# A change to a kernel

A Trainium2 kernel in Tile for eight cores. Each change is traced through the code before it is run; then its result is given, and at the end why.

## The inputs

From the reference program:

~~~python
D_MODEL = 1024
BATCH = 1
SEQ = 256
DEPTH = 1
DEC_BATCH = 1
DEC_SEQ = 512
PAST_LEN = 128
D_REC = 512
N_REC_HEADS = 8
REC_HEAD = D_REC // N_REC_HEADS
CONV_W = 4
CONV_LEFT = 2
LRU_C = 8.0
D_SGU = 512
N_SGU_HEADS = 8
SGU_HEAD = D_SGU // N_SGU_HEADS
CHUNK = 128
D_MIX = D_REC + D_SGU
D_IN = 2 * D_REC + 2 * D_SGU
N_GROUPS = 4
N_EXP_PER_GROUP = 4
N_EXPERTS = N_GROUPS * N_EXP_PER_GROUP
TOP_K = 2
D_EXPERT = 512
D_PLE = 256
EPS = 1e-6
kernel_name = "hymba_style_rglru_sgu_hiermoe_encoder"
~~~

The reference program's inputs, by name, type and shape, before any split over the cores:

~~~text
x_prompt: bfloat16 [1, 256, 1024]
x_sample: bfloat16 [1, 512, 1024]
p_prompt: bfloat16 [1, 1, 256, 256]
p_sample: bfloat16 [1, 1, 512, 256]
g_mix: bfloat16 [1, 1024]
w_in: bfloat16 [1, 1024, 2048]
conv_w: bfloat16 [1, 4, 512]
conv_b: bfloat16 [1, 512]
lru_w_a: bfloat16 [1, 2, 8, 64, 64]
lru_b_a: bfloat16 [1, 2, 512]
lru_w_x: bfloat16 [1, 2, 8, 64, 64]
lru_b_x: bfloat16 [1, 2, 512]
lru_lambda: bfloat16 [1, 2, 512]
sgu_ln_g: bfloat16 [1, 512]
sgu_ln_b: bfloat16 [1, 512]
sgu_w_s: bfloat16 [1, 8, 128, 128]
sgu_b_s: bfloat16 [1, 8, 128]
g_rec_out: bfloat16 [1, 512]
g_sgu_out: bfloat16 [1, 512]
w_out: bfloat16 [1, 1024, 1024]
g_ffn: bfloat16 [1, 1024]
w_router_group: bfloat16 [1, 1024, 4]
b_router_group: bfloat16 [1, 4]
w_router_expert: bfloat16 [1, 1024, 16]
b_router_expert: bfloat16 [1, 16]
w_exp_gate: bfloat16 [1, 16, 1024, 512]
w_exp_up: bfloat16 [1, 16, 1024, 512]
w_exp_down: bfloat16 [1, 16, 512, 1024]
g_ple: bfloat16 [1, 1024]
w_ple_gate: bfloat16 [1, 1024, 1024]
w_ple_proj: bfloat16 [1, 256, 1024]
g_final: bfloat16 [1024]
~~~

## The kernel

This version passes the check below. Lines that stand in the diff are not repeated here, as marked.

~~~python
import concourse.bass as bass
import concourse.tile as tile
from concourse import mybir
from concourse.masks import make_identity
F32 = mybir.dt.float32
BF = mybir.dt.bfloat16
ALU = mybir.AluOpType
AF = mybir.ActivationFunctionType
AX = mybir.AxisListType
GROUPS = [list(range(8))]
EPS = 1e-6
W = 28
HW = W // 2
NS = 8 * W
def input_shard_spec():
    c8 = ("core_a", "core_b", "hbm")
    return {
        "p_prompt": (None, None, c8, None),
        "p_sample": (None, None, c8, None),
        "conv_w": (None, None, c8),
        "conv_b": (None, c8),
        "lru_w_a": (None, None, c8, None, None),
        "lru_b_a": (None, None, c8),
        "lru_w_x": (None, None, c8, None, None),
        "lru_b_x": (None, None, c8),
        "lru_lambda": (None, None, c8),
        "sgu_ln_g": (None, c8),
        "sgu_ln_b": (None, c8),
        "sgu_w_s": (None, c8, None, None),
        "sgu_b_s": (None, c8, None),
# ... lines 31 to 48 stand in the diff
        tc.add_manual_dep(later.ins, earlier.ins.name,
                          mybir.DependencyInfo(mybir.DependencyClass.Sync, mybir.DependencyReason.DATA))
# ... lines 51 to 104 stand in the diff
        for hf in range(2):
            nc.sync.dma_start(wout[s_ * 64:s_ * 64 + 64, hf * 4:hf * 4 + 4], wo_v[s_][:, hf * 4:hf * 4 + 4])
# ... lines 107 to 128 stand in the diff
    wproj = T("wproj", [128, 2, 1024], BF)
    wple = T("wple", [128, 8, 1024], BF)
    def load_expert(dst, src, e, parts=2, after=None):
        v = ins[src][0, bass.ds(pid * 2 + e, 1)].rearrange("o (k p) n -> p (o k) n", p=128)
        n = v.shape[1] // parts
        for i in range(parts):
# ... lines 135 to 236 stand in the diff
        cc.wait_inc(cc.sems[0], 16, acquire=[st_all[:]])
    seqs = ((0, 256, 2), (256, 512, 260))
    xc = T("xc", [128, 768], BF)
    tr = T("tr", [128, 768])
    ti = T("ti", [128, 768])
    av = T("av", [128, 768])
# ... lines 243 to 285 stand in the diff
    nc.vector.tensor_tensor(var[:], sts[:, 6:12], var[:], ALU.subtract)
# ... lines 287 to 305 stand in the diff
        cc.wait_inc(cc.sems[0], 16, acquire=[mg[:]])
    gcf = T("gcf", [128, 8])
    nc.vector.tensor_copy(gcf[:], gcat[:])
    for r in range(8):
# ... lines 310 to 317 stand in the diff
        nc.tensor.matmul(pss[:], msq[:, r, :], bind[:], start=r == 0, stop=r == 7)
    sm = T("sm", [96, 2])
    nc.vector.tensor_scalar(sm[:], pss[:], 1.0 / 512, EPS, ALU.mult, ALU.add)
    s2 = T("s2", [96, 2])
    nc.gpsimd.tensor_tensor(s2[:], sm[:], mhalf[0:96, 0:2], ALU.pow)
    h = T("h", [96, 1024])
# ... lines 324 to 344 stand in the diff
        nc.vector.tensor_scalar(m[:], m[:], 1.0 / 1024, EPS, ALU.mult, ALU.add)
        r = T("r" + nm, [96, 1])
        nc.gpsimd.tensor_tensor(r[:], m[:], mhalf[0:96, 0:1], ALU.pow)
        return r
    r1 = rms(sq1, "f")
    pl = ps([96, 20])
    for k in range(8):
        nc.tensor.matmul(pl[:], hgT[:, k, :], wr[:, k, :], start=k == 0, stop=k == 7)
    lg = T("lg", [96, 20])
    nc.vector.scalar_tensor_tensor(lg[:], pl[:], r1[:], br[:], ALU.mult, ALU.add)
    gm = T("gm", [96, 2])
    nc.vector.tensor_reduce(gm[:, 0:1], lg[:, 0:4], AX.X, ALU.max)
    pen = T("pen", [96, 4])
    nc.vector.tensor_scalar(pen[:], lg[:, 0:4], gm[:, 0:1], -1e30, ALU.is_lt, ALU.mult)
    le = T("le", [96, 16])
    nc.vector.tensor_tensor(le[:].rearrange("p (g e) -> p g e", g=4), lg[:, 4:20].rearrange("p (g e) -> p g e", g=4),
                            pen[:].unsqueeze(2).to_broadcast([96, 4, 4]), ALU.add)
    m8 = T("m8", [96, 8])
    nc.vector.max(m8[:], le[:])
    mask = T("mask", [96, 16], BF)
    nc.vector.tensor_scalar(mask[:], le[:], m8[:, 1:2], None, ALU.is_ge)
    ppos = ps([96, 16])
    nc.tensor.matmul(ppos[:], utri[:], mask[:], start=True, stop=True)
    posm = T("posm", [96, 8, 2], BF)
    nc.vector.scalar_tensor_tensor(posm[:].rearrange("p d e -> p (d e)"), ppos[:], 1.0, mask[:], ALU.add, ALU.mult)
    t = T("t", [96, 1024], BF)
    nc.scalar.mul(t[:], hg[:], r1[:])
    P = T("P", [96, 2, 8, W], BF)
    for e in range(2):
        nc.vector.tensor_tensor(P[:, e], iota1[:].unsqueeze(1).to_broadcast([96, 8, W]),
                                posm[:, :, e:e + 1].to_broadcast([96, 8, W]), ALU.is_equal)
    xr = []
    for e in range(2):
        xs = T("xs%d" % e, [128, 8, 8, W], BF)
        for kk in range(4):
            pg = ps([128, 2, 8, W])
            for k in range(2):
                nc.tensor.matmul(pg[:, k].rearrange("p d w -> p (d w)"), t[:, (2 * kk + k) * 128:(2 * kk + k + 1) * 128],
                                 P[:, e].rearrange("p d w -> p (d w)"), start=True, stop=True)
            ev = nc.vector.tensor_copy if kk % 2 else nc.scalar.copy
            ev(xs[:, :, 2 * kk:2 * kk + 2, :].rearrange("p d k w -> p k d w"), pg[:])
        xe = T("xr%d" % e, [128, 8, 8, W], BF)
        with tc.collective(replica_groups=GROUPS, shared_outs=[xe[:]], sems=1) as cc:
            cc.remote_dma_broadcast_einops(xe[:].rearrange("p r k w -> p r (k w)"), xs[:].rearrange("p r k w -> p r (k w)"),
                                           remote_sem=cc.sems[0], rearrange="R P S F -> S P R F")
            cc.wait_inc(cc.sems[0], 16, acquire=[xe[:]])
        xr.append(xe)
    nc.vector.tensor_scalar(gm[:, 1:2], gm[:, 0:1], -1.0, None, ALU.mult)
    nm1 = T("nm1", [96, 1])
    nc.vector.tensor_scalar(nm1[:], m8[:, 0:1], -1.0, None, ALU.mult)
    ge = T("ge", [96, 4])
    gs = T("gs", [96, 1])
    nc.scalar.activation(ge[:], lg[:, 0:4], AF.Exp, bias=gm[:, 1:2], accum_out=gs[:])
    ex = T("ex", [96, 16])
    nc.scalar.activation(ex[:], le[:], AF.Exp, bias=nm1[:])
    sx = T("sx", [96, 16])
    es = T("es", [96, 1])
    nc.vector.scalar_tensor_tensor(sx[:], le[:], m8[:, 1:2], ex[:], ALU.is_ge, ALU.mult, accum_out=es[:])
    den = T("den", [96, 1])
    nc.vector.tensor_tensor(den[:], es[:], gs[:], ALU.mult)
    nc.vector.reciprocal(den[:], den[:])
    gate = T("gate", [96, 8, 2], BF)
    nc.vector.tensor_scalar(gate[:].rearrange("p r e -> p (r e)"), sx[:], den[:], None, ALU.mult)
    Pg = T("Pg", [96, 2, 2, 8, HW], BF)
    PTg = T("PTg", [8 * HW, 4, 96], BF)
    ptg = ps([8 * HW, 4, 96], BF)
    for e in range(2):
        for a in range(2):
            nc.vector.tensor_tensor(Pg[:, e, a], P[:, e, :, a * HW:(a + 1) * HW], gate[:, :, e:e + 1].to_broadcast([96, 8, HW]), ALU.mult)
            nc.tensor.transpose(ptg[:, 2 * e + a, :], Pg[:, e, a].rearrange("p d b -> p (d b)"), ident[0:96, 0:96])
    nc.vector.tensor_copy(PTg[:], ptg[:])
    pT = T("pT", [128, 2, 96], BF)
    ppt = ps([128, 2, 96], BF)
    for k in range(2):
        nc.tensor.transpose(ppt[:, k, :], p_sb[:, k * 128:(k + 1) * 128], ident[0:96, 0:96])
    nc.scalar.copy(pT[:], ppt[:])
    proj = T("proj", [96, 1024])
    for n in range(2):
        pj = ps([96, 512])
        for k in range(2):
            nc.tensor.matmul(pj[:], pT[:, k, :], wproj[:, k, n * 512:(n + 1) * 512], start=k == 0, stop=k == 1)
        nc.scalar.mul(proj[:, n * 512:(n + 1) * 512], pj[:], 0.5)
    sgs = st.enter_context(tc.sbuf_pool(name="sgs", bufs=3))
    hT = T("hT", [128, 2, 4, NS], BF)
    z = []
    for e in range(2):
        xv = xr[e][:].rearrange("p r k (a b) -> p k a r b", a=2)
        for m in range(4):
            pgu = ps([128, 2, NS])
            ms_ = slice(m * 128, (m + 1) * 128)
            for j, w in enumerate((w1, w3)):
                for k in range(8):
# ... lines 437 to 442 stand in the diff
                dep(nc.sync.dma_start(gple[:], ins["g_ple"][0:1, :].to_broadcast([96, 1024])), mm)
                dep(nc.sync.dma_start(gfin[:], ins["g_final"].rearrange("(o n) -> o n", o=1).to_broadcast([96, 1024])), mm)
            sg = sgs.tile([128, NS], BF, name="sg")
            nc.scalar.activation(sg[:], pgu[:, 0, :], AF.Silu)
            nc.vector.tensor_tensor(hT[:, e, m, :], sg[:], pgu[:, 1, :], ALU.mult)
        y = T("y%d" % e, [8 * HW, 2, 1024], BF)
        for a in range(2):
            for n in range(2):
                py = ps([8 * HW, 512])
                for m in range(4):
                    nc.tensor.matmul(py[:], hT[:, e, m, a * 8 * HW:(a + 1) * 8 * HW], w2[:, e, m, n * 512:(n + 1) * 512],
                                     start=m == 0, stop=m == 3)
                ev = nc.vector.tensor_copy if n else nc.scalar.copy
                ev(y[:, a, n * 512:(n + 1) * 512], py[:])
        ze = T("z%d" % e, [8 * HW, 2, 1024], BF)
        with tc.collective(replica_groups=GROUPS, shared_outs=[ze[:]], sems=1) as cc:
            cc.remote_dma_broadcast_einops(ze[:].rearrange("p a f -> p (a f)"), y[:].rearrange("p a f -> p (a f)"),
                                           remote_sem=cc.sems[0], rearrange="R (S w) f -> S (R w) f")
            cc.wait_inc(cc.sems[0], 16, acquire=[ze[:]])
        z.append(ze)
    h2 = T("h2", [96, 1024])
    t2 = T("t2", [96, 1024], BF)
    t2T = T("t2T", [128, 8, 96], BF)
    sq2 = T("sq2", [96, 2])
    pc0 = [ps([96, 512]) for n in range(2)]
    for e in range(2):
        for n in range(2):
            ns = slice(n * 512, (n + 1) * 512)
            for a in range(2):
                nc.tensor.matmul(pc0[n][:], PTg[:, 2 * e + a, :], z[e][:, a, ns], start=(e == 0 and a == 0), stop=(e == 1 and a == 1))
    for n in range(2):
        ns = slice(n * 512, (n + 1) * 512)
        nc.vector.tensor_tensor(h2[:, ns], h[:, ns], pc0[n][:], ALU.add)
        nc.vector.tensor_tensor(t2[:, ns], h2[:, ns], gple[:, ns], ALU.mult)
        nc.scalar.activation(junkA[0:96, ns], h2[:, ns], AF.Square, accum_out=sq2[:, n:n + 1])
        pt = ps([128, 4, 96], BF)
        for k in range(4):
            nc.tensor.transpose(pt[:, k, :], t2[:, n * 512 + k * 128:n * 512 + (k + 1) * 128], ident[0:96, 0:96])
        nc.scalar.copy(t2T[:, 4 * n:4 * n + 4, :], pt[:])
    r2 = rms(sq2, "p")
    r2h = T("r2h", [96, 1])
    nc.vector.tensor_scalar(r2h[:], r2[:], 0.5, None, ALU.mult)
    th = T("th", [96, 1024])
    sq3 = T("sq3", [96, 4])
    for n in range(4):
        ns = slice(n * 256, (n + 1) * 256)
        pq = ps([96, 256])
        for k in range(8):
            nc.tensor.matmul(pq[:], t2T[:, k, :], wple[:, k, ns], start=k == 0, stop=k == 7)
        nc.scalar.activation(th[:, ns], pq[:], AF.Tanh, scale=r2h[:])
        nc.vector.scalar_tensor_tensor(th[:, ns], th[:, ns], 1.0, proj[:, ns], ALU.add, ALU.mult)
        nc.vector.tensor_tensor(h2[:, ns], h2[:, ns], th[:, ns], ALU.add)
        nc.scalar.activation(junkA[0:96, ns], h2[:, ns], AF.Square, accum_out=sq3[:, n:n + 1])
    r3 = rms(sq3, "o")
    fin = T("fin", [96, 2, 512], BF)
    fin_all = T("fin_all", [96, 2, 8, 512], BF)
    for n in range(2):
        ns = slice(n * 512, (n + 1) * 512)
        nc.vector.scalar_tensor_tensor(fin[:, n], h2[:, ns], r3[:], gfin[:, ns], ALU.mult, ALU.mult)
        with tc.collective(replica_groups=GROUPS, shared_outs=[fin_all[:, n]], sems=1) as cc:
            cc.remote_dma_broadcast_einops(fin_all[:, n], fin[:, n], remote_sem=cc.sems[0], repeat="R p f -> S p R f")
            cc.wait_inc(cc.sems[0], 16, acquire=[fin_all[:, n]])
        nc.sync.dma_start(outs[0][0].rearrange("(r p) d -> p r d", p=32)[:, :, ns], fin_all[0:32, n])
        nc.scalar.dma_start(outs[1][0].rearrange("(r p) d -> p r d", p=64)[:, :, ns], fin_all[32:96, n])
~~~

## The check

Each version is built for the chip and then run in the instruction-level simulator with its race detector on. The run must end, and the outputs must be finite and agree with the reference within bounds. A version can fail by a data race, a semaphore race, a deadlock, NaN or inf, wrong values, a read of memory that it has not written, or a refusal by the build. The simulator fills memory that was never written with NaN and refuses most reads of bytes that still belong to an earlier tile. Tile gives a tile its slot at its first write; tiles of one tag take their slots in the order in which the code first writes them, while other ready work may be reordered; a deadlock over slots is found when the kernel is built.

## Change 1, to the kernel above

~~~diff
--- before.py
+++ after.py
@@ -31,18 +31,18 @@
     }
 def kernel(tc, ins, outs):
     nc = tc.nc
-    pid = nc.partition_id()
     from contextlib import ExitStack
     with ExitStack() as st:
-        body(nc, tc, pid, ins, outs, st)
-def body(nc, tc, pid, ins, outs, st):
+        body(nc, tc, ins, outs, st)
+def body(nc, tc, ins, outs, st):
     sb = st.enter_context(tc.sbuf_pool(name="sb", bufs=1))
-    pp = st.enter_context(tc.psum_pool(name="ps", bufs=8))
+    pp = st.enter_context(tc.psum_pool(name="ps", bufs=7))
+    pq1 = st.enter_context(tc.psum_pool(name="psb", bufs=1))
     def ps(shape, dt=F32):
         return pp.tile(shape, dt, name="bank")
-    shared = {"x_sb": "A", "fin_all": "A", "xT": "B", "z0": "B", "z1": "c1b", "zz1": "c1b", "S": "c1", "zz2": "c2", "h": "c2",
+    shared = {"x_sb": "A", "fin_all": "A", "xT": "B", "z0": "B", "z1": "c1b", "zz1": "c1b", "zz2": "c2", "h": "c2",
               "tr": "c3", "hT": "c3", "ti": "c4", "y0": "c4", "av": "c5", "h2": "c5", "bv": "c6", "th": "c6",
-              "dg": "c7", "y1": "c7", "xs0": "c8", "xs1": "c6", "hg": "c9", "xr1": "c4b", "vh": "c4b", "win": "c8", "junkV": "c9", "a2": "c10", "t": "c10"}
+              "dg": "c7", "vh": "c4b", "y1": "c7", "xs0": "c8", "xs1": "c6", "hg": "c9", "xr1": "c4b", "win": "c8", "junkV": "c9", "a2": "c10", "t": "c10"}
     def T(name, shape, dt=F32):
         return sb.tile(shape, dt, name=name, tag=shared.get(name, name))
     def dep(later, earlier):
@@ -51,54 +51,62 @@
     x_sb = T("x_sb", [128, 6, 1024], BF)
     xs_v = ins["x_sample"][0].rearrange("(i p) d -> p i d", p=128)
     nc.sync.dma_start(x_sb[:, 0:2, :], ins["x_prompt"][0].rearrange("(i p) d -> p i d", p=128))
-    nc.sync.dma_start(x_sb[:, 2:4, :], xs_v[:, 0:2, :])
-    nc.sync.dma_start(x_sb[:, 4:6, :], xs_v[:, 2:4, :])
+    pid = nc.partition_id()
     win = T("win", [128, 8, 4, 64], BF)
     win_v = ins["w_in"][0].rearrange("(k p) n -> p k n", p=128)
+    for slot, q in enumerate((0, 2, 1, 3)):
+        nc.scalar.dma_start(win[:, :, slot], win_v[:, :, bass.ds(pid * 64 + q * 512, 64)])
+    nc.scalar.dma_start(x_sb[:, 2:4, :], xs_v[:, 0:2, :])
+    nc.scalar.dma_start(x_sb[:, 4:6, :], xs_v[:, 2:4, :])
     gmix = T("gmix", [128, 8], BF)
+    nc.sync.dma_start(gmix[:], ins["g_mix"][0].rearrange("(k p) -> p k", p=128), allow_slow_non_contiguous=True)
     small = T("small", [128, 3], BF)
-    nc.scalar.dma_start(gmix[:], ins["g_mix"][0].rearrange("(k p) -> p k", p=128), allow_slow_non_contiguous=True)
-    for slot, q in enumerate((0, 2, 1, 3)):
-        nc.scalar.dma_start(win[:, :, slot, :], win_v[:, :, bass.ds(pid * 64 + q * 512, 64)])
-    for j, k in enumerate(("lru_b_a", "lru_b_x", "lru_lambda")):
+    for j, k in ((2, "lru_lambda"), (0, "lru_b_a"), (1, "lru_b_x")):
         nc.sync.dma_start(small[:, j:j + 1], ins[k][0].rearrange("d (c o) -> (d c) o", o=1))
     cw = T("cw", [64, 4], BF)
     nc.sync.dma_start(cw[:], ins["conv_w"][0].rearrange("k c -> c k"), allow_slow_non_contiguous=True)
-    cb = T("cb", [128, 1], BF)
+    cb = T("cb", [128, 2], BF)
     cbv = ins["conv_b"][0].rearrange("(c o) -> c o", o=1)
-    nc.sync.dma_start(cb[0:64, :], cbv)
-    nc.sync.dma_start(cb[64:128, :], cbv)
-    wa = T("wa", [64, 2, 64], BF)
-    wx = T("wx", [64, 2, 64], BF)
-    nc.sync.dma_start(wa[:], ins["lru_w_a"][0, :, 0].rearrange("d i j -> i d j"))
-    nc.sync.dma_start(wx[:], ins["lru_w_x"][0, :, 0].rearrange("d i j -> i d j"))
+    nc.sync.dma_start(cb[0:64, 0:1], cbv)
+    nc.sync.dma_start(cb[64:128, 0:1], cbv)
+    nc.sync.dma_start(cb[64:128, 1:2], ins["sgu_ln_g"][0].rearrange("(c o) -> c o", o=1))
+    wa = T("wa", [128, 64], BF)
+    wx = T("wx", [128, 64], BF)
+    nc.sync.dma_start(wa[:], ins["lru_w_a"][0, :, 0].rearrange("d i j -> (d i) j"))
+    nc.sync.dma_start(wx[:], ins["lru_w_x"][0, :, 0].rearrange("d i j -> (d i) j"))
     ws = T("ws", [128, 128], BF)
     nc.sync.dma_start(ws[:], ins["sgu_w_s"][0, 0])
-    lng = T("lng", [128, 64], BF)
     lnb = T("lnb", [128, 64], BF)
-    nc.sync.dma_start(lng[:], ins["sgu_ln_g"][0:1, :].to_broadcast([128, 64]))
     nc.sync.dma_start(lnb[:], ins["sgu_ln_b"][0:1, :].to_broadcast([128, 64]))
     bs = T("bs", [1, 128], BF)
     nc.sync.dma_start(bs[:], ins["sgu_b_s"][0])
     ident = T("ident", [128, 128], BF)
     make_identity(nc, ident[:])
-    ones = T("ones", [128, 128], BF)
+    ones = T("ones", [128, 512], BF)
     nc.vector.memset(ones[:], 1.0)
+    onesf = T("onesf", [128, 128])
+    nc.vector.memset(onesf[:], 1.0)
     mhalf = T("mhalf", [128, 8])
     nc.vector.memset(mhalf[:], -0.5)
+    zz1 = T("zz1", [128, 776], BF)
+    nc.vector.memset(zz1[:, 0:2], 0.0)
+    nc.vector.memset(zz1[:, 258:260], 0.0)
+    nc.vector.memset(zz1[:, 772:773], 0.0)
+    bind = T("bind", [128, 2], BF)
+    nc.vector.memset(bind[:], 0.0)
+    nc.vector.memset(bind[0:64, 0:1], 1.0)
+    nc.vector.memset(bind[64:128, 1:2], 1.0)
+    def warm(n, rhs):
+        pw = ps([128, rhs.shape[-1]])
+        for i in range(n):
+            nc.tensor.matmul(pw[:], ones[0:rhs.shape[0], 0:128], rhs, start=True, stop=True)
+    warm(9, ones[:])
     utri = T("utri", [96, 96], BF)
     nc.gpsimd.memset(utri[:], 0.0)
     nc.gpsimd.affine_select(out=utri[:], in_=utri[:], compare_op=ALU.is_ge, fill=1.0, base=0,
                             pattern=[[-1, 96]], channel_multiplier=1)
     iota1 = T("iota1", [96, W], BF)
     nc.gpsimd.iota(iota1[:], [[1, W]], base=1, channel_multiplier=0, allow_small_or_imprecise_dtypes=True)
-    bind = T("bind", [128, 2], BF)
-    nc.vector.memset(bind[:], 0.0)
-    nc.vector.memset(bind[0:64, 0:1], 1.0)
-    nc.vector.memset(bind[64:128, 1:2], 1.0)
-    gmf = T("gmf", [128, 8])
-    nc.vector.tensor_copy(gmf[:], gmix[:])
-    winf = win[:].rearrange("p k q c -> p k (q c)")
     wout = T("wout", [128, 8, 1024], BF)
     wo_v = ins["w_out"][0].rearrange("(s r c) n -> s c r n", s=2, c=64)
     for s_ in range(2):
@@ -107,22 +115,13 @@
     gcat = T("gcat", [128, 8], BF)
     nc.sync.dma_start(gcat[0:64, :], ins["g_rec_out"][0].rearrange("(r c) -> c r", c=64), allow_slow_non_contiguous=True)
     nc.sync.dma_start(gcat[64:128, :], ins["g_sgu_out"][0].rearrange("(r c) -> c r", c=64), allow_slow_non_contiguous=True)
-    wr = T("wr", [128, 8, 20], BF)
-    nc.sync.dma_start(wr[:, :, 0:4], ins["w_router_group"][0].rearrange("(k p) e -> p k e", p=128), allow_slow_non_contiguous=True)
-    nc.sync.dma_start(wr[:, :, 4:20], ins["w_router_expert"][0].rearrange("(k p) e -> p k e", p=128), allow_slow_non_contiguous=True)
-    br = T("br", [96, 20], BF)
-    nc.sync.dma_start(br[:, 0:4], ins["b_router_group"][0:1, :].to_broadcast([96, 4]))
-    nc.sync.dma_start(br[:, 4:20], ins["b_router_expert"][0:1, :].to_broadcast([96, 16]))
     xown = T("xown", [96, 1024], BF)
-    nc.sync.dma_start(xown[0:32, :], ins["x_prompt"][0, bass.ds(pid * 32, 32), :])
-    nc.sync.dma_start(xown[32:96, :], ins["x_sample"][0, bass.ds(pid * 64, 64), :])
     p_sb = T("p_sb", [96, 256], BF)
-    nc.sync.dma_start(p_sb[0:32, :], ins["p_prompt"][0, 0])
-    nc.sync.dma_start(p_sb[32:96, :], ins["p_sample"][0, 0])
     gffn = T("gffn", [96, 1024], BF)
     gple = T("gple", [96, 1024], BF)
     gfin = T("gfin", [96, 1024], BF)
-    nc.sync.dma_start(gffn[:], ins["g_ffn"][0:1, :].to_broadcast([96, 1024]))
+    wr = T("wr", [128, 8, 20], BF)
+    br = T("br", [96, 20], BF)
     w1 = T("w1", [128, 2, 8, 512], BF)
     w3 = T("w3", [128, 2, 8, 512], BF)
     w2 = T("w2", [128, 2, 4, 1024], BF)
@@ -135,102 +134,97 @@
             d = nc.sync.dma_start(dst[:, e, i * n:i * n + n], v[:, i * n:i * n + n])
             if after is not None:
                 dep(d, after)
-    load_expert(w1, "w_exp_gate", 0)
-    load_expert(w3, "w_exp_up", 0)
-    halfi = T("halfi", [128, 64], BF)
-    nc.vector.tensor_scalar(halfi[0:64, :], ident[0:64, 0:64], 0.5, None, ALU.mult)
-    nc.vector.tensor_scalar(halfi[64:128, :], ident[64:128, 64:128], 0.5, None, ALU.mult)
-    cwf = T("cwf", [64, 4])
-    nc.vector.tensor_copy(cwf[:], cw[:])
-    cbf = T("cbf", [128, 1])
-    nc.vector.tensor_copy(cbf[:], cb[:])
-    dcw = T("dcw", [64, 4, 128], BF)
-    for k in range(4):
-        for hh in range(2):
-            nc.vector.tensor_scalar(dcw[:, k, hh * 64:hh * 64 + 64], ident[0:64, 0:64], cwf[:, k:k + 1], None, ALU.mult)
-    hb = T("hb", [128, 2])
-    nc.vector.tensor_scalar(hb[:], small[:, 0:2], 0.5, None, ALU.mult)
-    spm = T("spm", [128, 2])
+    spm = T("spm", [128, 1])
     spe = T("spe", [128, 3])
     nc.scalar.activation(spe[:, 0:1], small[:, 2:3], AF.Abs)
     nc.scalar.activation(spe[:, 1:2], spe[:, 0:1], AF.Exp, scale=-1.0)
     nc.scalar.activation(spe[:, 2:3], spe[:, 1:2], AF.Ln, bias=1.0)
-    spr = T("spr", [128, 1])
-    nc.vector.tensor_scalar(spr[:], small[:, 2:3], -1.0, 0.0, ALU.mult, ALU.max)
-    nc.vector.tensor_tensor(spr[:], spr[:], spe[:, 2:3], ALU.add)
-    nc.vector.tensor_scalar(spm[:, 0:1], spr[:], -4.0, None, ALU.mult)
-    nc.vector.tensor_scalar(spm[:, 1:2], spr[:], -8.0, None, ALU.mult)
-    for k in range(8):
-        nc.vector.tensor_scalar(winf[:, k], winf[:, k], gmf[:, k:k + 1], None, ALU.mult)
-    wsT = T("wsT", [128, 128], BF)
-    pst = ps([128, 128], BF)
-    nc.tensor.transpose(pst[:], ws[:], ident[:])
-    nc.scalar.copy(wsT[:], pst[:])
+    for slot in range(4):
+        nc.vector.tensor_tensor(win[:, :, slot], win[:, :, slot], gmix[:].unsqueeze(2).to_broadcast([128, 8, 64]), ALU.mult)
     xT = T("xT", [128, 8, 768], BF)
     ssq = T("ssq", [128, 6])
+    rs = T("rs", [128, 6])
     junkA = T("junkA", [128, 1024], BF)
     junkV = T("junkV", [128, 1024], BF)
-    for i in range(6):
-        pt = ps([128, 8, 128], BF)
+    dg = T("dg", [128, 6, 128])
+    zz2 = T("zz2", [128, 768])
+    g2 = T("g2", [128, 768], BF)
+    gsq = T("gsq", [128, 768], BF)
+    u = T("u", [128, 768], BF)
+    vt = T("vt", [128, 6, 64], BF)
+    stt = T("stt", [128, 12])
+    pst = pq1.tile([128, 512], F32, name="pstat")
+    off = (2, 260, 516)
+    for j in range(3):
+        cs = slice(j * 256, (j + 1) * 256)
+        for i in (2 * j, 2 * j + 1):
+            pt = ps([128, 8, 128], BF)
+            for k in range(8):
+                nc.tensor.transpose(pt[:, k, :], x_sb[:, i, k * 128:(k + 1) * 128], ident[:])
+            nc.vector.tensor_copy(xT[:, :, i * 128:(i + 1) * 128], pt[:])
+            if i == 5:
+                nc.vector.tensor_tensor_reduce(junkV[:], x_sb[:, i, :], x_sb[:, i, :], 1.0, 0.0, ALU.mult, ALU.add, ssq[:, i:i + 1])
+            else:
+                nc.scalar.activation(junkA[:], x_sb[:, i, :], AF.Square, accum_out=ssq[:, i:i + 1])
+        js = slice(2 * j, 2 * j + 2)
+        nc.vector.tensor_scalar(ssq[:, js], ssq[:, js], 1.0 / 1024, EPS, ALU.mult, ALU.add)
+        nc.gpsimd.tensor_tensor(rs[:, js], ssq[:, js], mhalf[:, 0:2], ALU.pow)
+        p1 = ps([128, 256])
         for k in range(8):
-            nc.tensor.transpose(pt[:, k, :], x_sb[:, i, k * 128:(k + 1) * 128], ident[:])
-        if i % 2 == 0:
-            nc.vector.tensor_copy(xT[:, :, i * 128:(i + 1) * 128], pt[:])
-            nc.scalar.activation(junkA[:], x_sb[:, i, :], AF.Square, accum_out=ssq[:, i:i + 1])
-        else:
-            nc.scalar.copy(xT[:, :, i * 128:(i + 1) * 128], pt[:])
-            nc.vector.tensor_tensor_reduce(junkV[:], x_sb[:, i, :], x_sb[:, i, :], 1.0, 0.0, ALU.mult, ALU.add, ssq[:, i:i + 1])
-    rs = T("rs", [128, 6])
-    nc.vector.tensor_scalar(ssq[:], ssq[:], 1.0 / 1024, EPS, ALU.mult, ALU.add)
-    nc.gpsimd.tensor_tensor(rs[:], ssq[:], mhalf[:, 0:6], ALU.pow)
-    rsh = T("rsh", [128, 6], BF)
-    nc.vector.tensor_copy(rsh[:], rs[:])
-    rshf = T("rshf", [128, 6])
-    nc.vector.tensor_copy(rshf[:], rsh[:])
-    rsl = T("rsl", [128, 6])
-    nc.vector.tensor_tensor(rsl[:], rs[:], rshf[:], ALU.subtract)
-    dg = T("dg", [128, 6, 2, 128], BF)
-    S = T("S", [128, 768])
-    for i in range(6):
-        nc.vector.tensor_scalar(dg[:, i, 0, :], ident[:], rshf[:, i:i + 1], None, ALU.mult)
-        nc.vector.tensor_scalar(dg[:, i, 1, :], ident[:], rsl[:, i:i + 1], None, ALU.mult)
-    for j in range(3):
-        pS = ps([128, 256])
+            nc.tensor.matmul(p1[:], win[:, k, 0:2, :].rearrange("p q c -> p (q c)"), xT[:, k, cs], start=k == 0, stop=k == 7)
+        p2 = ps([128, 256])
+        for k in range(8):
+            nc.tensor.matmul(p2[:], win[:, k, 2:4, :].rearrange("p q c -> p (q c)"), xT[:, k, cs], start=k == 0, stop=k == 7)
+        S = ps([128, 256])
         for ii in range(2):
             i = 2 * j + ii
-            nc.tensor.matmul(pS[:, ii * 128:(ii + 1) * 128], ones[:], dg[:, i, 0, :], start=True, stop=False)
-            nc.tensor.matmul(pS[:, ii * 128:(ii + 1) * 128], ones[:], dg[:, i, 1, :], start=False, stop=True)
-        nc.scalar.copy(S[:, j * 256:(j + 1) * 256], pS[:])
-    zz1 = T("zz1", [128, 776], BF)
-    nc.vector.memset(zz1[:, 0:2], 0.0)
-    nc.vector.memset(zz1[:, 258:260], 0.0)
-    nc.vector.memset(zz1[:, 772:773], 0.0)
-    zz2 = T("zz2", [128, 768])
-    off = (2, 260, 516)
-    for j in range(3):
-        p2 = ps([128, 256])
-        for k in range(8):
-            nc.tensor.matmul(p2[:], winf[:, k, 128:256], xT[:, k, j * 256:(j + 1) * 256], start=k == 0, stop=k == 7)
-        nc.vector.tensor_tensor(zz2[:, j * 256:(j + 1) * 256], p2[:], S[:, j * 256:(j + 1) * 256], ALU.mult)
-        p1 = ps([128, 256])
-        for k in range(8):
-            nc.tensor.matmul(p1[:], winf[:, k, 0:128], xT[:, k, j * 256:(j + 1) * 256], start=k == 0, stop=k == 7)
-        nc.vector.tensor_tensor(zz1[:, off[j]:off[j] + 256], p1[:], S[:, j * 256:(j + 1) * 256], ALU.mult)
-    g2 = T("g2", [128, 768], BF)
-    nc.scalar.activation(g2[:], zz2[:], AF.Gelu_apprx_tanh)
-    u = T("u", [128, 768], BF)
-    nc.scalar.activation(u[64:128, 0:256], zz1[64:128, 2:258], AF.Gelu_apprx_tanh)
-    nc.scalar.activation(u[64:128, 256:768], zz1[64:128, 260:772], AF.Gelu_apprx_tanh)
-    vt = T("vt", [128, 6, 64], BF)
-    pv = ps([128, 6, 64], BF)
-    for i in range(6):
-        nc.tensor.transpose(pv[:, i, :], g2[64:128, i * 128:(i + 1) * 128], ident[64:128, 64:128])
-    nc.vector.tensor_copy(vt[:], pv[:])
-    stt = T("stt", [128, 12])
-    nc.vector.tensor_reduce(stt[:, 0:6], vt[:], AX.X, ALU.add)
-    vsq = T("vsq", [128, 6, 64])
-    nc.vector.tensor_tensor(vsq[:], vt[:], vt[:], ALU.mult)
-    nc.vector.tensor_reduce(stt[:, 6:12], vsq[:], AX.X, ALU.add)
+            nc.vector.tensor_scalar(dg[:, i, :], ident[:], rs[:, i:i + 1], None, ALU.mult)
+            nc.tensor.matmul(S[:, ii * 128:(ii + 1) * 128], onesf[:], dg[:, i, :], start=True, stop=True)
+        Ss = T("Ss%d" % (j % 2), [128, 256])
+        nc.scalar.copy(Ss[:], S[:])
+        nc.vector.tensor_tensor(zz2[:, cs], p2[:], Ss[:], ALU.mult)
+        nc.vector.tensor_tensor(zz1[:, off[j]:off[j] + 256], p1[:], Ss[:], ALU.mult)
+        nc.scalar.activation(g2[:, cs], zz2[:, cs], AF.Gelu_apprx_tanh)
+        nc.scalar.activation(u[64:128, cs], zz1[64:128, off[j]:off[j] + 256], AF.Gelu_apprx_tanh)
+        pv = ps([128, 2, 64], BF)
+        for ii in range(2):
+            ts = slice((2 * j + ii) * 128, (2 * j + ii + 1) * 128)
+            nc.tensor.transpose(pv[:, ii, :], g2[64:128, ts], ident[64:128, 64:128])
+        nc.vector.tensor_copy(vt[:, js, :], pv[:])
+        nc.gpsimd.tensor_tensor(gsq[64:128, cs], g2[64:128, cs], g2[64:128, cs], ALU.mult)
+        for ii in range(2):
+            i = 2 * j + ii
+            ts = slice(i * 128, (i + 1) * 128)
+            nc.tensor.matmul(pst[:, i:i + 1], g2[64:128, ts], ones[64:128, 0:1], start=True, stop=True)
+            nc.tensor.matmul(pst[:, 6 + i:7 + i], gsq[64:128, ts], ones[64:128, 0:1], start=True, stop=True)
+        if j == 0:
+            cwf = T("cwf", [64, 4])
+            nc.vector.tensor_copy(cwf[:], cw[:])
+            cbf = T("cbf", [128, 2])
+            nc.vector.tensor_copy(cbf[:, 0:1], cb[:, 0:1])
+            nc.vector.tensor_copy(cbf[64:128, 1:2], cb[64:128, 1:2])
+            dcw = T("dcw", [64, 4, 2, 64], BF)
+            for k in range(4):
+                nc.vector.tensor_scalar(dcw[:, k], ident[0:64, 0:64].unsqueeze(1).to_broadcast([64, 2, 64]), cwf[:, k:k + 1], None, ALU.mult)
+            halfi = T("halfi", [128, 64], BF)
+            nc.vector.tensor_scalar(halfi[0:64, :], ident[0:64, 0:64], 0.5, None, ALU.mult)
+            nc.vector.tensor_scalar(halfi[64:128, :], ident[64:128, 64:128], 0.5, None, ALU.mult)
+            hb = T("hb", [128, 2])
+            nc.vector.tensor_scalar(hb[:], small[:, 0:2], 0.5, None, ALU.mult)
+            spr = T("spr", [128, 1])
+            nc.vector.tensor_scalar(spr[:], small[:, 2:3], -1.0, 0.0, ALU.mult, ALU.max)
+            nc.vector.tensor_tensor(spr[:], spr[:], spe[:, 2:3], ALU.add)
+            nc.vector.tensor_scalar(spm[:], spr[:], -4.0, None, ALU.mult)
+            wsT = T("wsT", [128, 128], BF)
+            pws = ps([128, 128], BF)
+            nc.tensor.transpose(pws[:], ws[:], ident[:])
+            nc.vector.tensor_copy(wsT[:], pws[:])
+            B2 = T("B2", [128, 128])
+            pB = ps([128, 128])
+            nc.tensor.matmul(pB[64:128, :], lnb[:], wsT[:], start=True, stop=False)
+            nc.tensor.matmul(pB[64:128, :], ones[0:1, 0:64], bs[:], start=False, stop=True)
+            nc.vector.tensor_copy(B2[64:128, :], pB[64:128, :])
+    nc.vector.tensor_copy(stt[:], pst[:, 0:12])
     st_all = T("st_all", [128, 8, 12])
     with tc.collective(replica_groups=GROUPS, shared_outs=[st_all[:]], sems=1) as cc:
         cc.remote_dma_broadcast_einops(st_all[:], stt[:], remote_sem=cc.sems[0], repeat="R p f -> S p R f")
@@ -243,43 +237,53 @@
     a2 = T("a2", [128, 768])
     bv = T("bv", [128, 768])
     hh_ = T("hh_", [128, 768], BF)
+    def rev(t0, n):
+        return slice(t0 + n - 1, t0 - 1 if t0 else None, -1)
     for (t0, n, o) in seqs:
+        s = slice(t0, t0 + n)
         pc = ps([128, n])
         for k in range(4):
-            nc.tensor.matmul(pc[:], dcw[:, k, :], zz1[0:64, o - 2 + k:o - 2 + k + n], start=k == 0, stop=k == 3)
-        nc.vector.tensor_scalar(xc[:, t0:t0 + n], pc[:], cbf[:], None, ALU.add)
-    for (t0, n, o) in seqs:
+            nc.tensor.matmul(pc[:], dcw[:, k].rearrange("p a c -> p (a c)"), zz1[0:64, o - 2 + k:o - 2 + k + n], start=k == 0, stop=k == 3)
+        nc.scalar.activation(xc[0:64, s], pc[0:64, :], AF.Identity, bias=cbf[0:64, 0:1])
+        nc.vector.tensor_scalar(xc[64:128, rev(t0, n)], pc[64:128, :], cbf[64:128, 0:1], None, ALU.add)
         pr = ps([128, n])
-        nc.tensor.matmul(pr[:], wa[:].rearrange("i d j -> i (d j)"), xc[0:64, t0:t0 + n], start=True, stop=True)
-        nc.scalar.activation(tr[:, t0:t0 + n], pr[:], AF.Tanh, bias=hb[:, 0:1], scale=0.5)
         pi = ps([128, n])
-        nc.tensor.matmul(pi[:], wx[:].rearrange("i d j -> i (d j)"), xc[0:64, t0:t0 + n], start=True, stop=True)
-        nc.scalar.activation(ti[:, t0:t0 + n], pi[:], AF.Tanh, bias=hb[:, 1:2], scale=0.5)
-    for (t0, n, o) in seqs:
-        s = slice(t0, t0 + n)
-        nc.scalar.activation(a2[:, s], tr[:, s], AF.Exp, bias=spm[:, 1:2], scale=spm[:, 1:2])
-        nc.scalar.activation(av[:, s], tr[:, s], AF.Exp, bias=spm[:, 0:1], scale=spm[:, 0:1])
-        nc.vector.tensor_scalar(a2[:, s], a2[:, s], 1.0, None, ALU.min)
+        for (dst, w) in ((pr, wa), (pi, wx)):
+            nc.tensor.matmul(dst[0:64, :], w[0:64, :], xc[0:64, s], start=True, stop=True)
+            nc.tensor.matmul(dst[64:128, :], w[64:128, :], xc[64:128, s], start=True, stop=True)
+        nc.scalar.activation(tr[:, s], pr[:], AF.Tanh, bias=hb[:, 0:1], scale=0.5)
+        nc.scalar.activation(av[:, s], tr[:, s], AF.Exp, bias=spm[:], scale=spm[:])
+        nc.scalar.activation(ti[:, s], pi[:], AF.Tanh, bias=hb[:, 1:2], scale=0.5)
+        nc.vector.scalar_tensor_tensor(a2[:, s], av[:, s], 1.0, av[:, s], ALU.min, ALU.mult)
         nc.vector.scalar_tensor_tensor(bv[:, s], ti[:, s], 1.0, xc[:, s], ALU.add, ALU.mult)
-    for (t0, n, o) in seqs:
-        s = slice(t0, t0 + n)
-        nc.scalar.activation(a2[:, s], a2[:, s], AF.Sqrt, bias=1.0, scale=-1.0)
-        nc.vector.tensor_tensor(bv[:, s], bv[:, s], a2[:, s], ALU.mult)
-        nc.vector.tensor_tensor_scan(hh_[0:64, s], av[0:64, s], bv[0:64, s], 0.0, ALU.mult, ALU.add)
-        rv = slice(t0 + n - 1, t0 - 1 if t0 else None, -1)
-        nc.vector.tensor_tensor_scan(hh_[64:128, rv], av[64:128, rv], bv[64:128, rv], 0.0, ALU.mult, ALU.add)
+    warm(4, xc[:, 256:768])
     yT = T("yT", [128, 8, 96], BF)
     ysl = (yT[:, :, 0:32], yT[:, :, 32:96])
     def own(ap, n):
         return ap.rearrange("c (s f) -> c s f", s=8)
     for q, (t0, n, o) in enumerate(seqs):
+        s = slice(t0, t0 + n)
+        nc.vector.tensor_scalar(a2[:, s], a2[:, s], 1.0, None, ALU.min)
+        nc.scalar.activation(a2[:, s], a2[:, s], AF.Sqrt, bias=1.0, scale=-1.0)
+        nc.vector.tensor_tensor(bv[:, s], bv[:, s], a2[:, s], ALU.mult)
+        nc.vector.tensor_tensor_scan(hh_[:, s], av[:, s], bv[:, s], 0.0, ALU.mult, ALU.add)
         ph = ps([64, n])
-        nc.tensor.matmul(ph[:], halfi[:], hh_[:, t0:t0 + n], start=True, stop=True)
-        nc.vector.tensor_tensor(ysl[q][0:64], own(ph[:], n), own(g2[0:64, t0:t0 + n], n), ALU.mult)
+        nc.tensor.matmul(ph[:], halfi[0:64, :], hh_[0:64, s], start=True, stop=False)
+        nc.tensor.matmul(ph[:], halfi[64:128, :], hh_[64:128, rev(t0, n)], start=False, stop=True)
+        nc.vector.tensor_tensor(ysl[q][0:64], own(ph[:], n), own(g2[0:64, s], n), ALU.mult)
     sts = T("sts", [128, 12])
     got_stats = nc.vector.tensor_reduce(sts[:], st_all[:].rearrange("p r s -> p s r"), AX.X, ALU.add)
-    load_expert(w1, "w_exp_gate", 1, after=got_stats)
-    load_expert(w3, "w_exp_up", 1, after=got_stats)
+    late = [(xown[0:32, :], ins["x_prompt"][0, bass.ds(pid * 32, 32), :]),
+            (xown[32:96, :], ins["x_sample"][0, bass.ds(pid * 64, 64), :]),
+            (gffn[:], ins["g_ffn"][0:1, :].to_broadcast([96, 1024])),
+            (wr[:, :, 0:4], ins["w_router_group"][0].rearrange("(k p) e -> p k e", p=128)),
+            (wr[:, :, 4:20], ins["w_router_expert"][0].rearrange("(k p) e -> p k e", p=128)),
+            (br[:, 0:4], ins["b_router_group"][0:1, :].to_broadcast([96, 4])),
+            (br[:, 4:20], ins["b_router_expert"][0:1, :].to_broadcast([96, 16])),
+            (p_sb[0:32, :], ins["p_prompt"][0, 0]), (p_sb[32:96, :], ins["p_sample"][0, 0])]
+    for (d_, s_) in late:
+        dep(nc.sync.dma_start(d_, s_, allow_slow_non_contiguous=True), got_stats)
+    load_expert(w1, "w_exp_gate", 0, after=got_stats)
     nc.vector.tensor_scalar(sts[:], sts[:], 1.0 / 512, None, ALU.mult)
     var = T("var", [128, 6])
     nc.vector.tensor_tensor(var[:], sts[:, 0:6], sts[:, 0:6], ALU.mult)
@@ -287,19 +291,20 @@
     nc.vector.tensor_scalar(var[:], var[:], 0.0, EPS, ALU.max, ALU.add)
     rstd = T("rstd", [128, 6])
     nc.gpsimd.tensor_tensor(rstd[:], var[:], mhalf[:, 0:6], ALU.pow)
-    vh = T("vh", [128, 6, 64])
-    vn = T("vn", [128, 6, 64], BF)
+    vh = T("vh", [128, 6, 64], BF)
     for i in range(6):
         nc.vector.tensor_scalar(vh[:, i, :], vt[:, i, :], sts[:, i:i + 1], rstd[:, i:i + 1], ALU.subtract, ALU.mult)
-    nc.gpsimd.tensor_tensor(vh[:], vh[:], lng[:].unsqueeze(1).to_broadcast([128, 6, 64]), ALU.mult)
-    nc.gpsimd.tensor_tensor(vn[:], vh[:], lnb[:].unsqueeze(1).to_broadcast([128, 6, 64]), ALU.add)
+    sgt = T("sgt", [128, 768], BF)
     for q, (t0, n, o) in enumerate(seqs):
+        s = slice(t0, t0 + n)
         pm = ps([128, n])
         for i in range(n // 128):
-            o_ = pm[64:128, i * 128:(i + 1) * 128]
-            nc.tensor.matmul(o_, ones[0:1, 0:64], bs[:], start=True, stop=False)
-            nc.tensor.matmul(o_, vn[:, t0 // 128 + i, :], wsT[:], start=False, stop=True)
-        nc.vector.tensor_tensor(ysl[q][64:128], own(pm[64:128, :], n), own(u[64:128, t0:t0 + n], n), ALU.mult)
+            nc.tensor.matmul(pm[64:128, i * 128:(i + 1) * 128], vh[:, t0 // 128 + i, :], wsT[:], start=True, stop=True)
+        nc.vector.scalar_tensor_tensor(sgt[64:128, s].rearrange("c (i t) -> c i t", t=128),
+                                       pm[64:128, :].rearrange("c (i t) -> c i t", t=128), cbf[64:128, 1:2],
+                                       B2[64:128, :].unsqueeze(1).to_broadcast([64, n // 128, 128]), ALU.mult, ALU.add)
+        nc.vector.tensor_tensor(ysl[q][64:128], own(sgt[64:128, s], n), own(u[64:128, s], n), ALU.mult)
+    warm(6, yT[:].rearrange("p s f -> p (s f)")[:, 0:512])
     mg = T("mg", [128, 8, 96], BF)
     with tc.collective(replica_groups=GROUPS, shared_outs=[mg[:]], sems=1) as cc:
         cc.remote_dma_broadcast_einops(mg[:], yT[:], remote_sem=cc.sems[0], rearrange="R P S F -> S P R F")
@@ -310,8 +315,9 @@
         nc.vector.tensor_scalar(wout[:, r], wout[:, r], gcf[:, r:r + 1], None, ALU.mult)
     msq = T("msq", [128, 8, 96], BF)
     got_mg = nc.vector.tensor_tensor(msq[:], mg[:], mg[:], ALU.mult)
-    for e in range(2):
-        load_expert(w2, "w_exp_down", e, after=got_mg)
+    load_expert(w3, "w_exp_up", 0, after=got_mg)
+    load_expert(w1, "w_exp_gate", 1, after=got_mg)
+    load_expert(w3, "w_exp_up", 1, after=got_mg)
     dep(nc.sync.dma_start(wproj[:], ins["w_ple_proj"][0].rearrange("(k p) n -> p k n", p=128)), got_mg)
     pss = ps([96, 2])
     for r in range(8):
@@ -324,21 +330,31 @@
     hg = T("hg", [96, 1024], BF)
     hgT = T("hgT", [128, 8, 96], BF)
     sq1 = T("sq1", [96, 4])
-    for n in range(4):
+    pab = [[ps([96, 512]) for i in range(2)] for j in range(2)]
+    def wout_mm(n):
         ns = slice(n * 256, (n + 1) * 256)
-        pa = ps([96, 256])
-        pb = ps([96, 256])
+        bs_ = slice((n % 2) * 256, (n % 2 + 1) * 256)
+        pa, pb = pab[n // 2]
         for r in range(8):
-            nc.tensor.matmul(pa[:], mg[0:64, r, :], wout[0:64, r, ns], start=r == 0, stop=r == 7)
-            nc.tensor.matmul(pb[:], mg[64:128, r, :], wout[64:128, r, ns], start=r == 0, stop=r == 7)
-        nc.vector.scalar_tensor_tensor(h[:, ns], pa[:], s2[:, 0:1], xown[:, ns], ALU.mult, ALU.add)
-        nc.vector.scalar_tensor_tensor(h[:, ns], pb[:], s2[:, 1:2], h[:, ns], ALU.mult, ALU.add)
+            nc.tensor.matmul(pa[:, bs_], mg[0:64, r, :], wout[0:64, r, ns], start=r == 0, stop=r == 7)
+            nc.tensor.matmul(pb[:, bs_], mg[64:128, r, :], wout[64:128, r, ns], start=r == 0, stop=r == 7)
+        nc.vector.scalar_tensor_tensor(h[:, ns], pa[:, bs_], s2[:, 0:1], xown[:, ns], ALU.mult, ALU.add)
+        nc.vector.scalar_tensor_tensor(h[:, ns], pb[:, bs_], s2[:, 1:2], h[:, ns], ALU.mult, ALU.add)
         nc.vector.tensor_tensor(hg[:, ns], h[:, ns], gffn[:, ns], ALU.mult)
         nc.scalar.activation(junkA[0:96, ns], h[:, ns], AF.Square, accum_out=sq1[:, n:n + 1])
+    def hg_tr(n):
         pt = ps([128, 2, 96], BF)
         for k in range(2):
             nc.tensor.transpose(pt[:, k, :], hg[:, n * 256 + k * 128:n * 256 + (k + 1) * 128], ident[0:96, 0:96])
         nc.scalar.copy(hgT[:, 2 * n:2 * n + 2, :], pt[:])
+    wout_mm(0)
+    wout_mm(1)
+    wout_mm(2)
+    hg_tr(0)
+    wout_mm(3)
+    hg_tr(1)
+    hg_tr(2)
+    hg_tr(3)
     def rms(sq, nm):
         m = T("m" + nm, [96, 1])
         nc.vector.tensor_reduce(m[:], sq[:], AX.X, ALU.add)
@@ -437,6 +453,8 @@
                     mm = nc.tensor.matmul(pgu[:, j, :].rearrange("p (a r b) -> p a r b", a=2, r=8), w[:, e, k, ms_], xv[:, k],
                                           start=k == 0, stop=k == 7)
             if e == 0 and m == 0:
+                for e_ in range(2):
+                    load_expert(w2, "w_exp_down", e_, after=mm)
                 for hf in range(4):
                     dep(nc.sync.dma_start(wple[:, 2 * hf:2 * hf + 2],
                                           ins["w_ple_gate"][0].rearrange("(k p) n -> p k n", p=128)[:, 2 * hf:2 * hf + 2]), mm)
~~~

### Trace

1. The diff, hunk by hunk.
 - Setup: `pid` moves into `body`. The PSUM pool drops to 7 banks and a 1-bank pool `psb` is added. Tag "c1" goes.
 - Loads: `win` and part of `x_sb` go on the scalar queue. `cb` is now [128,2], `wa` and `wx` are [128,64]. `lng` goes, `ones` widens, and `onesf` and `warm` are new.
 - Late loads: `xown`, `gffn`, `wr`, `br`, `p_sb` and some expert weights move.
 - Front: one loop over j, with fp32 `dg`, `Ss0/Ss1`, `gsq`, `pst` and `B2`.
 - Recurrence: the upper 64 partitions hold time-reversed data. There is one scan, and `ph` takes two half-K matmuls.
 - SGU: gain and bias are applied after the spatial matmul.
 - Output projection: `pab` holds four banks. `w2` loads after the first `mm`.

2. PSUM slots. 7 + 1 = 8 banks. `pst` is [128,512] F32, 2048 B, one bank. In a j trip the `bank` tiles come in the order pt, pt, p1, p2, S, pv, each released by its evacuation. `pab` pins four slots once written, which leaves three for the one-bank `pt` tiles. `wout_mm(3)` needs no new slot, so no cycle forms.

3. SBUF space, per partition. Shared tags: A 16384, B 12288, c1b and c2 4096 each, c3 3584, c4 to c8 5 × 4096, c9 2048, c4b 3584, c10 3072, in all 69632. Big weights: w1, w3, w2, wout, wple 16384 each plus wproj 4096, giving 155648. Constants and gains (`ones` 1024, `onesf` 512, `ident`, `utri`, `xown`, `p_sb`, three gains, `wr`, `br`) add 11048, giving 166696. Front tiles (`junkA`, `g2`, `gsq`, `u`, `vt`, two `Ss`, `dcw`, `B2` and others) add 12032, giving 178728. Seven tiles of 1536 (`xc`, `hh_`, `yT`, `mg`, `msq`, `sgt`, `hgT`) give 189480. Late tiles (`xr0`, `proj`, `t2`, `fin`, `sgs` and others) add 17984, giving 207464. Small tiles are about 1.2 KiB, about 2 KiB with padding to 32 B. That is near 209500 against about 212800, so it fits with roughly 3 KiB spare.

4. Are all bytes written before use? `zz1` is written at 2:258, 260:516 and 516:772, with memsets at 0:2, 258:260 and 772:773. The convolution's last read for the first sequence is 3:259, for the second 261:773. `cbf[0:64,1]` is never written, but only `cbf[64:128,1:2]` is read. `pst` columns i and 6+i for i = 0..5 cover 0:12. `gsq` and `B2` are written and read on 64:128 only. The late tiles are loaded in program order before their readers. Nothing is read unwritten.

5. `pst` bits: each matmul there has `start=True` and clears the bank's written bits. The Trainium skill's PSUM page says that only bits are cleared, not data, and every group is one matmul. The earlier columns stand. The same holds for the two 128-column halves of `S`, and for `wout_mm(1)` in columns 256:512 after `wout_mm(0)` has finished its group.

6. Arithmetic of the SGU change. `vh` is normalised without gain. `B2[c,t]` sums `lnb` against `wsT` and adds `bs`, and the final operation multiplies by `cbf[64:128,1:2]`, the gain loaded into `cb[64:128,1:2]`. This equals the old expression. That instruction has one PSUM tensor, `pm`; `B2` and the scalar are in SBUF. Legal.

7. Arithmetic of the recurrence. `rev(0,256)` is `slice(255, None, -1)`; `rev(256,512)` is `slice(767, 255, -1)`. `xc[64:128]` is stored reversed, the gates use `wa[64:128]` (d=1 under "(d i) j"), so all upper rows are reversed consistently. One forward scan serves both halves. `ph` reads `hh_[64:128, rev(t0, n)]`, restoring time order. `a2` = min(a,1)·a, then min 1, matches the old square. Values agree.

8. Slots by tag. `Ss0` at j=0 and again at j=2 shares one slot; its readers at j=0 are the two multiplies into `zz2` and `zz1`, both before j=2 in code, so the release can come. `vh` in c4b precedes `xr1`; `win` in c8 precedes `xs0`. No reversal of order.

9. Now the half-K matmuls. First `pr`: `dst[0:64, :]` uses rows 0:64 and columns 0:64, `dst[64:128, :]` uses rows 64:128 and columns 64:128. These are different row tiles in one bank, but in quadrants 0-1 and 2-3. The skill's PSUM page quotes a vendor warning about different row tiles in one bank, while its measured collisions are per bank × quadrant. This spot is doubtful, not decided.

10. Then `ph = ps([64, n])`:
 `nc.tensor.matmul(ph[:], halfi[0:64, :], hh_[0:64, s], start=True, stop=False)`
 `nc.tensor.matmul(ph[:], halfi[64:128, :], hh_[64:128, rev(t0, n)], start=False, stop=True)`
 The first uses rows 0:64, columns 0:64, the second rows 64:128, columns 0:64. Both write partitions 0:64 of one bank: q=0 all 256 columns, q=1 all 512. Is there a wait between them? Both are on the tensor engine, so they have queue order only. The skill's TensorE page states that matmuls in distinct row groups run concurrently, starting about 4 ns apart, against more than 100 ns of streaming at n=256. So the second streams while the first still writes the same bank and quadrants.

11. Does any line close it? `hh_[:, s]` comes from one scan, so both operands become ready together and no semaphore separates the pair. The old code used a single K=128 matmul here and had no such pair. The skill's PSUM page says that two TensorE writes from different row tiles of one tiling mode into one bank × quadrant raise the collision error, and leaves the synchronisation to software. Both matmuls use K=64 and M=64, the same mode. By contrast `pab` gives the 0:64 and 64:128 halves separate tiles, hence separate banks. Nothing closes the pair in `ph`.

12. Neighbours of other added matmuls. `pB` pairs a K=128 matmul with a K=1 one; the first occupies every row group, so the second shares rows with it and is no disjoint row tile. `pst` uses only rows 64:128. `warm` uses K=128 into its own bank. These stand.

13. Weighing. Space, slots, values and initialisation hold. The fault that remains is the pair of unordered row-tile writes into `ph`, met on both trips whenever the two stream together, with `pr` and `pi` as weaker cases. The forecast is a PSUM bank conflict; the remaining doubt is whether the checker separates row tiles as the chip does.

Verdict before the run: it fails with a data race (chance of passing: 22 in 100).

### Result

The version failed with a data race.

~~~text
concourse.bass_interp.WorkerRaceCondition: Worker process crashed during simulation: 1 (exit code 1), 2 (exit code 1), 3 (exit code 1), 4 (exit code 1), 5 (exit code 1), 6 (exit code 1), 7 (exit code 1), 8 (exit code 1)
Worker 1 raised bass_rust.PsumBankConflict: PSUM bank conflict (core 0): PE WRITE(bank_493) and the earlier PE WRITE(bank_493) both use PSUM bank 0, partitions 0-31, and nothing orders them: the earlier instruction is PE instruction #300 and engine PE is only synchronized with PE instructions through #282. PSUM collision: two Tensor Engine matmuls from different row tiles (stationary operands at SBUF partitions 0 and 64, tiling mode 64x64) write the same PSUM bank quadrant (partitions 0-63 and 0-63) without ordering. The PE array runs different row tiles of one tiling mode concurrently; on trn [cut]
Prior Instruction I-494 :  PE Matmult wait:S[DVE_88]>=70 out=[dt.float32@bank_493_set:[[256, 64], [1, 256]]] in=[dt.bfloat16@hh__446_set:[[768, 64], [1, 256]], dt.bfloat16@halfi_291_set:[[64, 64], [1, 64]]] start_tensor_calc=True stop_tensor_calc=False tile_size=(64, 64) tile_position=(0, 0) ldweights=False  layer=timed_kernel
Current Instruction I-495 :  PE Matmult out=[dt.float32@bank_493_set:[[256, 64], [1, 256]]] in=[dt.bfloat16@hh__446_set+49407:[[768, 64], [-1, 256]], dt.bfloat16@halfi_291_set+4096:[[64, 64], [1, 64]]] start_tensor_calc=False stop_tensor_calc=True tile_size=(64, 64) tile_position=(64, 0) ldweights=False  update:S[PE_88]+=6 layer=timed_kernel
Prior Instruction Traceback:
File "kernel.py", line 36, in kernel
body(nc, tc, ins, outs, st)
File "kernel.py", line 271, in body
nc.tensor.matmul(ph[:], halfi[0:64, :], hh_[0:64, s], start=True, stop=False)
~~~

## Trying a fix

Steps 10 and 11 found this: `I-494` at `tile_position=(0, 0)` and `I-495` at `(64, 0)` are the unordered pair on `bank_493`, which is `ph`. The message is cut. Zero-padded K=128 weights put both on one row tile and keep the single scan. `pr` and `pi` split quadrants.

~~~diff
--- before.py
+++ after.py
@@ -207,7 +207,8 @@
             for k in range(4):
                 nc.vector.tensor_scalar(dcw[:, k], ident[0:64, 0:64].unsqueeze(1).to_broadcast([64, 2, 64]), cwf[:, k:k + 1], None, ALU.mult)
-            halfi = T("halfi", [128, 64], BF)
-            nc.vector.tensor_scalar(halfi[0:64, :], ident[0:64, 0:64], 0.5, None, ALU.mult)
-            nc.vector.tensor_scalar(halfi[64:128, :], ident[64:128, 64:128], 0.5, None, ALU.mult)
+            halfi = T("halfi", [128, 2, 64], BF)
+            nc.vector.memset(halfi[:], 0.0)
+            nc.vector.tensor_scalar(halfi[0:64, 0, :], ident[0:64, 0:64], 0.5, None, ALU.mult)
+            nc.vector.tensor_scalar(halfi[64:128, 1, :], ident[64:128, 64:128], 0.5, None, ALU.mult)
             hb = T("hb", [128, 2])
             nc.vector.tensor_scalar(hb[:], small[:, 0:2], 0.5, None, ALU.mult)
@@ -269,6 +270,6 @@
         nc.vector.tensor_tensor_scan(hh_[:, s], av[:, s], bv[:, s], 0.0, ALU.mult, ALU.add)
         ph = ps([64, n])
-        nc.tensor.matmul(ph[:], halfi[0:64, :], hh_[0:64, s], start=True, stop=False)
-        nc.tensor.matmul(ph[:], halfi[64:128, :], hh_[64:128, rev(t0, n)], start=False, stop=True)
+        nc.tensor.matmul(ph[:], halfi[:, 0, :], hh_[:, s], start=True, stop=False)
+        nc.tensor.matmul(ph[:], halfi[:, 1, :], hh_[:, rev(t0, n)], start=False, stop=True)
         nc.vector.tensor_tensor(ysl[q][0:64], own(ph[:], n), own(g2[0:64, s], n), ALU.mult)
     sts = T("sts", [128, 12])
~~~

Both `ph` matmuls now span all 128 rows, so neither can run beside the other as a separate row tile. The zero half of each weight slice removes the wrongly timed half of `hh_`, which the scan has written in full. `halfi` grows by 128 bytes per partition, against the roughly 3 KiB that step 3 counts as spare. What remains is a fault later in the kernel that this stop hid, such as one in the SGU or output projection. Chance of passing: 82 in 100.

The patched version passed the check.

The check reports neither the pair in `ph` nor a second fault behind it; the patched version was not run on a chip. The patch cures the fault, as both matmuls now use the whole array height, and it keeps the single scan. It gives up the overlap of the two row groups and costs 128 bytes per partition and one memset. `pr` and `pi` stay split over row tiles within one bank.

## Why change 1 failed

The deciding rule is in the Trainium skill's PSUM page: two TensorE writes from different row tiles of one tiling mode into one bank × quadrant need ordering by software, and queue order does not supply it. Before the change, one matmul over all 128 rows filled `ph`, so no pair existed.

A chip would report it too: that page measured error 1004 for such pairs at four or more fp32 columns.

The trace in hindsight. Steps 10 and 11 decided it, and they hold. Two details are loose: step 2's list of `bank` tiles omits `pws` and `pB`, which the trip j=0 takes after `pv`, and the `win` loads of step 1 were on the scalar queue before the change.

The closing doubt of step 13 is settled: the checker does separate row tiles. The weaker case of steps 9 and 13, `pr` and `pi`, was issued before `ph` without a report, and the patched version still has it; its writes fall in quadrants 0-1 and 2-3. That shows what the checker accepts. On a chip it is not run, and the vendor sentence quoted on the PSUM page forbids the whole bank.

To carry over. When two partial-K matmuls write one PSUM bank, as when one full-height matmul is split, check whether they use different row tiles of one tiling mode and write the same bank quadrants, whether or not they accumulate; queue order on the tensor engine does not order that pair.
